# A change to a kernel

A Trainium2 kernel in Tile. Each change is traced through the code before it is run; then its result is given, and at the end why.

## The inputs

From the reference program:

~~~python
D_MODEL = 2048
BATCH = 1
SEQ = 512
DEPTH = 2
N_MIXERS = 2
N_ATTN_LAYERS = (DEPTH + 1) // 2
N_RWKV_LAYERS = DEPTH // 2
N_VRES_LAYERS = max(N_RWKV_LAYERS - 1, 0)
DA_HEAD_DIM = 128
DA_VALUE_DIM = 2 * DA_HEAD_DIM
DA_HEADS = D_MODEL // DA_VALUE_DIM
DA_WIDTH = DA_HEADS * DA_VALUE_DIM
DA_IN_COLS = 4 * DA_WIDTH
ROPE_THETA = 10000.0
Q_BLOCK = 128
RW_HEAD_DIM = 64
RW_HEADS = D_MODEL // RW_HEAD_DIM
RW_WIDTH = RW_HEADS * RW_HEAD_DIM
DECAY_RANK = max(32, int(round(1.8 * D_MODEL ** 0.5 / 32)) * 32)
ICLR_RANK = max(32, int(round(1.8 * D_MODEL ** 0.5 / 32)) * 32)
VRES_RANK = max(32, int(round(1.3 * D_MODEL ** 0.5 / 32)) * 32)
RW_IN_COLS = 4 * RW_WIDTH + DECAY_RANK + ICLR_RANK
RW_SPLITS = [RW_WIDTH, 2 * RW_WIDTH, 3 * RW_WIDTH, 4 * RW_WIDTH, 4 * RW_WIDTH + DECAY_RANK]
GN_EPS = 64e-5
NORM_EPS = 1e-6
kernel_name = "hybrid_diffattn_rwkv7_interleaved"
F32 = jnp.float32
~~~

The reference program's inputs, by name, type and shape:

~~~text
x: float32 [1, 512, 2048]
positions: int32 [1, 512]
norm_w: float32 [2, 2048]
da_w_in: float32 [1, 2048, 8192]
da_q_gain: float32 [1, 128]
da_k_gain: float32 [1, 128]
da_lam_q1: float32 [1, 128]
da_lam_k1: float32 [1, 128]
da_lam_q2: float32 [1, 128]
da_lam_k2: float32 [1, 128]
da_subln_w: float32 [1, 256]
da_w_out: float32 [1, 2048, 2048]
rw_w_in: float32 [1, 2048, 8384]
rw_mu: float32 [1, 8384]
rw_w0: float32 [1, 2048]
rw_decay_up: float32 [1, 96, 2048]
rw_a0: float32 [1, 2048]
rw_iclr_up: float32 [1, 96, 2048]
rw_k_k: float32 [1, 2048]
rw_k_a: float32 [1, 2048]
rw_r_k: float32 [1, 32, 64]
rw_gn_w: float32 [1, 2048]
rw_gn_b: float32 [1, 2048]
rw_w_out: float32 [1, 2048, 2048]
rw_vres_down: float32 [0, 2048, 64]
rw_vres_mu: float32 [0, 64]
rw_v0: float32 [0, 2048]
rw_vres_up: float32 [0, 64, 2048]
~~~

## The kernel

This version passes the check below. Parts that the changes do not touch are left out, as marked.

~~~python
import math
from contextlib import ExitStack
import numpy as np
import concourse.bacc as _bacc
import concourse.bass as bass
import concourse.tile as tile
from concourse import mybir
from concourse._compat import with_exitstack
from concourse.bass_utils import run_bass_kernel_spmd
from concourse.masks import make_identity
F32 = mybir.dt.float32
F32R = mybir.dt.float32r
# ... lines 13 to 19 left out
P = 128
D = 2048
T = 512
KT = D // P
NT = T // P
NH = 8
# ... lines 26 to 52 left out
def load_w(g, raw, part, k0, ks, queue=None):
    w, c = part
    with g.tc.issue_after(g.last) if g.last and not queue else ExitStack():
        ld = (queue or g.nc.sync).dma_start(out=raw[:, ks.start : ks.stop], in_=w[c][:, k0 + ks.start : k0 + ks.stop])
    g.last = ld.ins if g.last and not queue else g.last
    return ld.ins
def add_w(g, raw, part, k0):
    w, c = part
    return g.nc.gpsimd.dma_start(out=raw[:], in_=w[c][:, k0 : k0 + KG], accum_op=ALU.add).ins
@urgent
def split_w(g, parts, kg, cols, k0, raw=None, fine=False, turn=None):
    nc = g.nc
    if raw is None:
        raw = g.wraw.tile([P, kg, cols], F32, name="wraw", tag="wraw")
        if turn:
            g.fetch(k0, kg)
        load_w(g, raw, parts, k0, slice(0, kg))
    hi = g.wh.tile([P, kg, cols], F32R, name="wh", tag="wh")
    lo = g.wl.tile([P, kg, cols], F32R, name="wl", tag="wl")
    for ks in [slice(k, k + 1) for k in range(kg)] if fine else [slice(0, kg)]:
        k = k0 + ks.start
# ... lines 74 to 91 left out
class Chain:
    def __init__(self, g, steps, delay=0):
        self.steps, self.wait = steps, delay
        g.chains.append(self)
    def step(self, g):
        with g.tc.high_priority(offset=SCAN):
            self.wait = next(self.steps, None)
        for on, done in enumerate((g.state, g.copied)):
            if done and g.later and g.later[0][0] == on:
                with g.tc.issue_after(done.ins):
# ... lines 102 to 117 left out
def unit_tok(g, aH, aL, parts, cols, npp=NT, more=None, late=True, turn=None, behind=None):
# ... lines 119 to 121 left out
    KG = 1024 // cols
    m = None
    for k0 in range(0, KT, KG):
        raw, fine = g.first.pop(0) if g.first else (None, False)
        wh, wl = split_w(g, parts, KG, cols, k0, raw, fine, turn)
        by_k = fine or more and late and k0 + KG == KT
        order = [(k, t) for k in range(KG) for t in range(NT)] if by_k else \
                [(k, t) for t in range(NT) for k in range(KG)]
        for i, (k, t) in enumerate(order):
            if more and i in (0, 2, 4):
                more(k0 + (k + 1 + i % 4 // 2 if by_k else KG + i // 2), m)
            kk = k0 + k
            s = slice(t * P, (t + 1) * P)
            with g.tc.issue_after(behind) if behind and not m else ExitStack():
                m = mm3(nc, pts[t][:, :cols], aH[kk][:, s], aL[kk][:, s], wh[:, k, :], wl[:, k, :],
                        kk == 0, kk == KT - 1, g)
    return pts
def rope_tables(g, aps):
# ... lines 140 to 143 left out
    rows = g.work.tile([P, 4, P], F32, name="ropein", tag="a", bufs=1)
# ... lines 145 to 148 left out
    inv = rows[:, 2, 0:64]
# ... lines 150 to 167 left out
    for i, nm in enumerate(("da_q_gain", "da_k_gain")):
        gn = rows[:, i]
# ... lines 170 to 176 left out
def lambda_full(g, aps):
# ... lines 178 to 180 left out
    for i in (1, 2):
# ... lines 182 to 186 left out
        nc.vector.reduce_sum(s[:], a[:], AX.X)
        nc.scalar.activation(s[:], s[:], AF.Exp)
        e.append(s)
# ... lines 190 to 192 left out
def copy_out(g, dst, ps):
    with g.tc.high_priority(offset=AHEAD):
        for d, p in zip(dst, ps):
            m = g.nc.scalar.copy(d, p[:])
    return m.ins
def head_qk(g, t1s, sq, ts):
    nc, w = g.nc, g.work
    n, at = len(ts), slice(ts[0], ts[-1] + 1)
    ss = g.small.tile([P, n, 4], F32, name="ss", tag="ss")
    rr = g.small.tile([P, n, 4], F32, name="rr", tag="rr")
    for i, t in enumerate(ts):
# ... lines 204 to 213 left out
        nc.vector.reduce_sum(ss[:, i, :], squares[:].rearrange("p (c d) -> p c d", c=4), AX.X)
# ... lines 215 to 240 left out
def head_vg(g, h, vg, G):
    nc, w = g.nc, g.work
    V = w.tile([P, NT, 256], F32R, name="V", tag="V", bufs=1)
    VL = w.tile([P, NT, 256], F32R, name="VL", tag="VL", bufs=1)
# ... lines 245 to 252 left out
    g.gated = ta.ins, gd.ins
    return V, VL, G
def attention(g, h, qkT, qkL, sq, V, VL, G, gap, rows=None, keys=()):
    nc, w = g.nc, g.work
    last, due = [], []
    blocks = [Ctx() for _ in range(NT)]
    def scores(t):
        b, N = blocks[t], (t + 1) * P
# ... lines 261 to 264 left out
        for c in range(2):
            s = g.ps.tile([P, 512], F32, name="sc", tag="pa", bufs=2)
            ts = slice(t * P, (t + 1) * P)
            mm3(nc, s[:, :N], qkT[:, c, ts], qkL[:, c, ts], qkT[:, 2 + c, 0:N], qkL[:, 2 + c, 0:N], True, True)
            nc.vector.tensor_tensor_reduce(
                out=s[:, :N], in0=s[:, :N], in1=g.mask[:, (NT - 1 - t) * P :], scale=1.0, scalar=NEG,
# ... lines 271 to 274 left out
            nc.scalar.activation(p_[:, :N], s[:, :N], AF.Exp, bias=nb[:, c : c + 1],
                                 scale=sq[:, t, c : c + 1], accum_out=sm[:, c : c + 1])
            pr.append(p_)
# ... lines 278 to 282 left out
        nc.vector.scalar_tensor_tensor(b.a[:, :N], pr[1][:, :N], rho[:], pr[0][:, :N], ALU.mult, ALU.add)
    def turn(t):
        b, N = blocks[t], (t + 1) * P
# ... lines 286 to 288 left out
        b.at = w.tile([P, 512], F32R, name="at", tag="at", bufs=1)
        b.al = w.tile([P, 512], F32R, name="al", tag="al", bufs=1)
        nc.scalar.copy(b.at[:, :N], pt[:, :N])
        nc.vector.tensor_sub(b.al[:, :N], pt[:, :N], b.at[:, :N].bitcast(F32))
# ... lines 293 to 309 left out
    def turn_y(t):
# ... lines 311 to 315 left out
        if rows is None:
            if h == NH - 2:
                if t == 0:
                    last.append(w.tile([P, NT, 2, 2, P], F32R, name="yT", tag="sA2", bufs=1))
                hi, lo = last[0][:, t, 0], last[0][:, t, 1]
# ... lines 321 to 329 left out
            due.append((1, ts, lo))
# ... lines 331 to 333 left out
        if t == 0:
            last.extend([[g.hp.tile([P, T], F32R, name=n, tag=n) for n in ("hH", "hL")] for _ in range(2)])
        for c, (hh, hl) in enumerate(last):
# ... lines 337 to 362 left out
    if rows is not None:
        rows += last
# ... lines 365 to 371 left out
def split_rows(g, src, tags, bufs, n=KT, late=KT, behind=()):
    out = []
    for k in range(n):
        yr = g.work.tile([P, T], F32, name="yr", tag=tags[k % len(tags)], bufs=bufs)
        g.nc.sync.dma_start(out=yr[:], in_=src[k * P : (k + 1) * P, :])
        with ExitStack() as after:
            for ins in behind if k >= late else ():
                after.enter_context(g.tc.issue_after(ins))
            out.append(split_row(g, yr[:]))
    return out
NH4 = 8
KG = 2
def input_sums(g, pairs, late):
    nc, w = g.nc, g.work
    if not late:
# ... lines 387 to 397 left out
        g.sums = {"S1": parts("sA", "sA2"), "S2": parts("sB", "sB2"),
                  "S4": parts("dd0H", "dd0L", "dd1H", "dd1L", "sC2"),
                  "S3": [(g.hH[k][:, 256:512], g.hL[k][:, 256:512]) for k in range(NH4)]}
    def put(nm, k, o, scale=1.0):
        hi, lo = g.sums[nm][k]
# ... lines 403 to 410 left out
    for k in range(NH4):
        (a, b), (c, d) = [(pairs[k][:, i, 0:256], pairs[k][:, i, 256:512]) for i in range(2)]
        if late:
            with g.tc.high_priority(offset=SCAN if k < 2 else 0):
                put("S3", k, a, norm(k))
# ... lines 416 to 418 left out
        put("S1", k, d)
        mixed(d, a, minus[:, k : k + 1], ALU.add)
        put("S2", k, d)
        nc.vector.scalar_tensor_tensor(c, c, norm(k + NH4), d, ALU.mult, ALU.add)
        put("S4", k, c)
        nc.vector.tensor_sub(a, a, b)
def first_tiles(g, aps, h):
    g.Ts = [g.work.tile([P, KG, 512], F32, name="T" + "abcd"[i], tag="T" + "abcd"[i], bufs=1) for i in range(NH4 // KG)]
    for i, t in enumerate(g.Ts):
        load_w(g, t, qk_cols(aps, h), i * KG, slice(0, KG))
def take(g, acc, ps, op=ALU.add, of=None):
    with g.tc.high_priority(offset=SCAN):
        for a, p, o in zip(acc, ps, of or acc):
            g.nc.vector.tensor_tensor(out=a, in0=o, in1=p[:], op=op)
def unit_head(g, aps, h, t1s, sq, turned):
    nc = g.nc
    c1, c2 = qk_cols(aps, h), vg_cols(aps, h)
    acc1 = g.work.tile([P, 2, 512], F32, name="acc1", tag="acc1", bufs=1)
    acc = [None, None, acc1[:, 0], acc1[:, 1]]
    q = [t[:] for t in t1s]
    N = NH4 // KG
    last = h == NH - 1
    def pair():
        return [g.pp.tile([P, 512], F32, name="pp", tag="pp") for _ in range(2)]
    def load(i, k0, parts):
        pool, tag, bufs = (g.work, "Te", 1) if i == N - 1 else (g.wraw, "wraw", 3)
        raw = pool.tile([P, KG, 512], F32, name="wraw", tag=tag, bufs=bufs)
        g.loaded = load_w(g, raw, parts, k0 + i * KG, slice(0, KG))
        return raw
    def split(raw):
        return split_w(g, None, KG, 512, 0, raw)
    def block(k0, t0):
        return lambda k, t: [x[k0 + k][:, t0 + t * P : t0 + (t + 1) * P] for x in (g.hH, g.hL)]
    def form(nm, i):
        return lambda k, t: [x[:, t * P : (t + 1) * P] for x in g.sums[nm][i * KG + k]]
    def products(out, lhs, raw, start=False, end=False):
        wt = split(raw)
        for t in range(2):
            first = start
            for lo in range(2):
                for k in range(KG):
                    for x in lhs(k, t)[: 2 - lo]:
                        m = nc.tensor.matmul(out[t][:], x, wt[lo][:, k, :], start=first, stop=end and lo == 1 and k == KG - 1,
# ... lines 462 to 464 left out
    def all_groups(out, lhs, raw, start=False, end=False, then=None, also=None):
        added = None
        for i in range(N):
            r = raw(i)
            products(out, lhs(i), r, start and i == 0, end and i == N - 1)
            adds = [(r, then, i)] if then else []
            if also:
                adds += [(also[n], (c2, 0), n) for n in ((0,), (), (), (1, 2, 3))[i]]
            for x, k0, n in adds:
                with g.tc.issue_after(added) if added else ExitStack():
                    added = add_w(g, x, k0[0], k0[1] + n * KG)
    def s4(out, keep, start=False, end=False):
        def raw(i):
            keep.append(load(i, NH4, c2))
            if last and i == 0:
                g.reloaded = g.loaded
            return keep[-1]
        all_groups(out, lambda i: form("S4", i), raw, start, end, None if last else (c2, 0))
    chained = lambda i: g.Ts[i]
    y = pair()
    all_groups(y, lambda i: block(NH4 + i * KG, 0), lambda i: load(i, NH4, c1), True, True)
    copy_out(g, q[:2], y)
    y = pair()
    all_groups(y, lambda i: block(i * KG, 0), chained, True, False, (c2, 0))
    take(g, q[:2], y)
    X = pair()
    all_groups(X, lambda i: form("S1", i), chained, True, last, (c2, NH4))
    copy_out(g, acc[2:], X)
    b22 = []
    if last:
        b22 += [load(i, NH4, c2) for i in range(N)]
    else:
        s4(X, b22, end=True)
        G, acc[:2] = gates(g)
        copy_out(g, acc[:2], X)
    all_groups(y, lambda i: form("S2", i), chained, then=(c1, NH4), also=last and b22)
    if last:
        G, acc[:2] = gates(g)
    take(g, acc[:2], y, ALU.subtract, acc[2:] if last else None)
    def square():
        X = pair()
        all_groups(X, lambda i: block(NH4 + i * KG, 256), chained, True, True)
        return X
    def third():
        for i in range(N):
            products(y, form("S3", i), b22[i], end=i == N - 1)
        take(g, acc[2:], y, ALU.subtract)
    head_qk(g, t1s, sq, [0, 1])
    if last:
        copy_out(g, q[2:], square())
        third()
        take(g, q[2:], y)
        head_qk(g, t1s, sq, [2, 3])
        turned()
        X = pair()
        s4(X, [], True, True)
        take(g, acc[:2], X)
        return head_vg(g, h, acc, G)
    turned()
    third()
    copy_out(g, q[2:], y)
    values = head_vg(g, h, acc, G)
    X = square()
    first_tiles(g, aps, h + 1)
    take(g, q[2:], X)
    head_qk(g, t1s, sq, [2, 3])
    return values
class Rows:
    def __init__(self, pairs, i):
        self.pairs, self.i = pairs, i
    def __getitem__(self, k):
# ... lines 536 to 544 stand in the diff
                    nc.vector.tensor_add(r[:, k], *(x[:].bitcast(F32) for x in src[k0 + k]))
        else:
            with g.tc.issue_after(g.begun):
                nc.gpsimd.dma_start(out=r, in_=src[k0 * P : (k0 + KG) * P, :].rearrange("(k p) t -> p k t", p=P))
    (a, b), (c, d) = [(r[:, :, 0:256], r[:, :, 256:512]) for r in rows]
    out = {}
    for nm, o, x, y, op in (("S1", d, b, d, ALU.subtract), ("S3", b, a, b, ALU.subtract),
                            ("S2", d, d, a, ALU.subtract), ("S4", c, c, d, ALU.add)):
        with g.tc.issue_after(g.rowsplit):
            nc.vector.tensor_tensor(out=o, in0=x, in1=y, op=op)
        tags = homes[i][nm]
        n = KG if len(tags) < 2 * KG else 1
        if len(tags) == 1:
            pool, t, m = tags[0]
            both = pool.tile([P, 2, n, 256], F32R, name="f" + nm, tag=t, bufs=m)
            at = [both[:, 0], both[:, 1]]
        else:
            at = [pool.tile([P, n, 256], F32R, name="f" + nm, tag=t, bufs=m)[:] for pool, t, m in tags]
        out[nm] = []
        for x in range(KG // n):
            hi, lo, v = at[2 * x], at[2 * x + 1], o[:, x * n : (x + 1) * n]
            nc.scalar.copy(hi, v)
# ... lines 567 to 573 stand in the diff
            for t in range(2):
                aH, aL = lhs(k, t)
                mm3(nc, out[t][:], aH, aL, wt[0][:, k, :], wt[1][:, k, :], first and k == 0, end and k == KG - 1,
                    g, True)
    def block(k0, t0):
        return lambda k, t: [x[:, t0 + t * P : t0 + (t + 1) * P] for x in rows[k0 + k]]
    def prod(out, i, form, raw, first=False, end=False):
# ... lines 581 to 592 stand in the diff
    def take(nm, ps, op=ALU.add):
# ... lines 594 to 633 stand in the diff
    take("22", X, ALU.subtract)
    done("22")
    take("21", X)
    for i in range(N):
        if i == last and begin:
            begin(g.m)
        prod(z, i, "22", Ts[i], i == 0, i == last)
    take("21", z)
    done("21")
def loader(g, w, homes):
    homes = list(homes)
    def load(k0, c):
        homes.append(homes.pop(0))
        pool, tag, bufs = homes[-1]
        raw = pool.tile([P, KG, 512], F32, name="wraw", tag=tag, bufs=bufs)
        load_w(g, raw, (w, c), k0, slice(0, KG))
        return raw
    return load
def flat(t):
    n = "abc"[: len(t.shape) - 1]
    n = " ".join(n)
    return t[:].rearrange(f"p {n} -> p ({n})").rearrange("p (k c) -> p k c", k=KG)
def layer0(g, aps):
    nc, tc = g.nc, g.tc
    lx = ExitStack()
    g.lc = lx.enter_context(tc.tile_pool(name="lc0", bufs=1))
    with ExitStack() as cx:
        g.work = cx.enter_context(tc.tile_pool(name="work", bufs=2))
        t1_tile = lambda: g.work.tile([P, 512], F32, name="t1", tag="t1", bufs=4)
        pairs = [g.work.tile([P, 2, T], F32, name="pair", tag=tag, bufs=1)
                 for tag in ("acc1", "G", "V", "VL", "Ta", "Tb", "Tc", "Td")]
        xT = [p[:, i] for i in range(2) for p in pairs]
        ss = g.const.tile([P, NT], F32, name="ss0")
        def load_x(k, n):
            for k in range(k, k + n):
                with tc.issue_after(g.last) if g.last else ExitStack():
                    g.last = nc.sync.dma_start(out=xT[k], in_=aps["xT"][:, k]).ins
        def load_first(k0, ks, queue=None):
            return load_w(g, g.first[k0 // 2][0], qk_cols(aps, 0), k0, ks, queue)
# ... lines 673 to 678 left out
        with tc.high_priority(offset=AHEAD):
            g.first += [(g.wraw.tile([P, 2, 512], F32, name="wraw", tag="wraw"), i == 0) for i in range(3)]
# ... lines 681 to 684 left out
            g.last = load_w(g, g.first[0][0], qk_cols(aps, 0), 0, slice(0, 1), nc.sync)
            warmed = warm_up(10)
            on = g.small.tile([P, 1], F32, name="on", tag="so")
# ... lines 688 to 699 left out
        def turn(n, a, d):
            for k in range(len(g.hH), len(g.hH) + n):
                with tc.high_priority(offset=AHEAD), tc.issue_after(a), tc.issue_after(d):
                    g.made.append(make_h(g, xT[k], k))
        qk0 = unit_tok(g, g.hH, g.hL, qk_cols(aps, 0), 512, turn=turn, behind=warmed)
        g.last = None
# ... lines 706 to 721 left out
        nc.vector.reduce_sum(ss[:], sc[:], AX.X)
# ... lines 723 to 740 left out
        before = None
        for h in range(NH):
# ... lines 743 to 755 left out
            else:
# ... lines 757 to 759 left out
                input_sums(g, pairs, False)
# ... lines 761 to 767 left out
                input_sums(g, pairs, True)
# ... lines 769 to 774 left out
        rows = []
        for k in range(KT - 2):
            rows.append([g.hp.tile([P, T], F32R, name=n, tag=n) for n in ("hH", "hL")])
            for x, d in zip(rows[k], g.ys):
                with tc.issue_after(g.reloaded):
                    loaded = nc.sync.dma_start(out=x[:].bitcast(F32), in_=d[k * P : (k + 1) * P, :]).ins
        ch = Chain(g, attention(g, h, *before, 20, rows, rest), 16)
        def all_rows(n, _):
            if n >= KT - 1:
                ch.finish(g)
        yH, yL = Rows(rows, 0), Rows(rows, 1)
        g.ssx = g.const.tile([P, NT, 4], F32, name="ssx")
        g.hH, g.hL, xs = [], [], []
        def new_x(cb):
# ... lines 789 to 792 left out
            xs.append(xq)
# ... lines 794 to 800 left out
        sums = []
        one = lambda *tags: [(g.const if t[:2] == "dd" else g.work, t, {"t1": 4, "th": 2, "gs": 2}.get(t, 1))
                             for t in tags]
        homes = ({"S1": one("dd0H", "dd0L"), "S2": one("VL"), "S4": one("t1", "t1"), "S3": one("t1", "t1")},
                 {"S1": one("Td"), "S2": one("sA2"), "S4": one("acc1"), "S3": one("Ta")},
                 {"S1": one("at", "al"), "S2": one("sC2"), "S4": one("dd1H", "dd1L"),
                  "S3": one("Tc")})
        def all_sums(n, _):
            if n >= 4 * len(sums) + 2 and len(sums) < NS // KG:
                frow = g.work.tile([P, 2, KG, 512], F32, name="frow", tag=("qkT", "qkL")[len(sums) % 2],
                                   bufs=1)
                sums.append(sum_forms(g, rows, len(sums), [frow[:, i] for i in range(2)], homes))
# ... lines 813 to 820 left out
        acc = {nm: [xq[c][:, 2 * t + i, :] for i in range(2)] for nm, (t, c) in PLACES.items()}
        def done(nm):
# ... lines 823 to 825 left out
        def banks(i):
            if i < 2:
                return [g.pp.tile([P, 512], F32, name="pp", tag="pp") for _ in range(2)]
            return [g.ps.tile([P, 512], F32, name="z", tag="pa", bufs=2) for _ in range(2)]
        T2 = g.work.tile([P, KG, 512], F32, name="T2", tag="Tb", bufs=1)
        load = loader(g, aps["da_w_out"], ((g.wraw, "wraw", 3), (g.work, "V", 1), (g.wraw, "wraw", 3),
                                              (g.work, "G", 1), (g.wraw, "wraw", 3)))
# ... lines 833 to 836 left out
        def normalise(half):
            with tc.high_priority(offset=SOLVE if half.start else 0):
                nc.vector.reduce_sum(ss[:, half], g.ssx[:, half], AX.X)
# ... lines 840 to 844 left out
        def more_h(n, m):
            for k in range(len(g.hH), min(n, KT)):
# ... lines 847 to 853 left out
                with tc.high_priority(offset=AHEAD):
                    make_h(g, ps[:], KT + k)
        def half_h(k, half, m, bank=(g.ps, "pa", 2)):
# ... lines 857 to 865 left out
            for i in range(2):
                with tc.high_priority(offset=AHEAD if half else SOLVE):
                    make_h(g, ps[:, 256 * i : 256 * i + 256], KT + k + i, k + i, half)
        def begin(m):
# ... lines 870 to 875 left out
        seven(g, aps["da_w_out"], load, rows, sums, 2, 3, acc, [flat(g.C), flat(g.S), T2], banks, done, begin)
# ... lines 877 to 879 left out
        def products(k, wt, s, m):
            for c in range(2):
                wh, wl = [x[:, k % 4, c * RK : (c + 1) * RK] for x in wt]
                m = mm3(nc, pts[c][:RK, s], wh, wl, g.hH[k][:, s], g.hL[k][:, s],
                        k == 0 and s.start == 0, k == KT - 1, g, True)
            return m
        m, wts = g.m, []
        turns = [(k, half) for half in range(2) for k in range(0, KT // 2, 2)]
        for i, (k, half) in enumerate(turns):
            if 0 < i < len(turns) - 1:
                half_h(*turns[i + 1], m)
            elif i:
                more_h(KT // 2 + 1, m)
            if half == 0 and k % 4 == 0:
                wts.append(split_w(g, lora, 4, 2 * RK, k))
            for kk in (k, k + 1):
                m = products(kk, wts[kk // 4], slice(256 * half, 256 * half + 256), m)
        for k in range(KT // 2, KT):
            if k % 4 == 0:
                wts.append(split_w(g, lora, 4, 2 * RK, k))
# ... lines 900 to 902 left out
        for i in range(2):
# ... lines 904 to 906 left out
            g.dwda.append(split_act(g, m[:RK, :], g.const, f"dd{i}"))
    lx.close()
def make_h(g, ps, col, k=None, half=None):
    nc = g.nc
    if not half:
        g.hH.append(g.hp.tile([P, T], F32R, name="hH", tag="hH"))
        g.hL.append(g.hp.tile([P, T], F32R, name="hL", tag="hL"))
# ... lines 914 to 919 left out
def split_act(g, src, pool, tag):
    nc = g.nc
    hh = pool.tile(list(src.shape), F32R, name="sH" + tag, tag=tag + "H", bufs=1)
    hl = pool.tile(list(src.shape), F32R, name="sL" + tag, tag=tag + "L", bufs=1)
    nc.scalar.copy(hh[:], src)
    nc.vector.tensor_sub(hl[:], src, hh[:].bitcast(F32))
    return hh, hl
def unit_chan(g, parts, cols, step=P, more=None, behind=(0, None), pts=None):
# ... lines 928 to 930 left out
    KG = 8 if cols == P else 4
    m = None
    for k0 in range(0, KT, KG):
        wh, wl = split_w(g, parts, KG, cols, k0)
        for k, c in [(k, c) for k in range(KG) for c in range(n)]:
            s = slice(c * step, (c + 1) * step)
            kk = k0 + k
            if more and c == 0:
                more(kk + 2, m)
            m = mm3(nc, pts[c][:step, :], wh[:, k, s], wl[:, k, s], g.hH[kk][:], g.hL[kk][:],
                    kk == 0, kk == KT - 1, g)
# ... lines 942 to 945 left out
def shift_mix(g, ps, rows, mu, omu, tag, bufs=2):
    nc, w = g.nc, g.work
    o_ = w.tile([P, T], F32, name="mix" + tag, tag=tag, bufs=bufs)
    nc.scalar.activation(o_[:rows, :], ps[:rows, :], AF.Copy, scale=omu)
    nc.vector.scalar_tensor_tensor(o_[:rows, 1:], ps[:rows, 0 : T - 1], mu, o_[:rows, 1:], ALU.mult, ALU.add)
    return o_
C = 64
NC_ = T // C
HALF = 32
# ... lines 955 to 958 left out
def rwkv_consts(g, aps):
# ... lines 960 to 969 left out
    with g.tc.issue_after(g.gated[1]):
# ... lines 971 to 986 left out
def rwkv_masks(g):
# ... lines 988 to 991 left out
    g.TT = [c.tile([P, NC_, 2, C], F32, name=f"TT{i}") for i in range(2)]
    for TT in g.TT:
        nc.gpsimd.memset(TT[:], 0.0)
    g.hdec = c.tile([P, 1], F32, name="hdec")
    nc.gpsimd.memset(g.hdec[:], -0.5 * DECAY)
    bones = g.work.tile([P, P], F32, name="bones", tag="X", bufs=1)
# ... lines 998 to 1012 left out
def stage1(g, j, k, up):
# ... lines 1014 to 1018 left out
    for i, nm in enumerate(("hw0", "ha0")):
# ... lines 1020 to 1024 left out
        th.append(o)
# ... lines 1026 to 1029 left out
    p.E = w.tile([P, NC_, C + 1], F32, name="E", tag="E", bufs=1)
    p.gam = g.small.tile([P, NC_], F32, name="gam", tag="gam", bufs=3)
    p.AR = w.tile([P, NC_, 2, C], F32, name="AR", tag="AR", bufs=3)
    p.BK = w.tile([P, NC_, 2, C], F32, name="BK", tag="BK", bufs=1)
# ... lines 1034 to 1039 left out
    def exponentials():
        nc.scalar.activation(p.E[:, :, 0], m[:], AF.Exp, scale=-1.0)
        nc.scalar.activation(p.E[:, :, 1:], l[:], AF.Exp)
        nc.scalar.activation(l[:], l[:], AF.Exp, scale=-1.0)
        nc.scalar.activation(p.f[:], tha[:], AF.Identity, bias=col("omka"), scale=col("hka"))
    def queries():
        nc.vector.tensor_mul(p.f[:], p.f[:], k[:])
        nc.vector.scalar_tensor_tensor(p.AR[:, :, 0, :], ch(k[:]), col("nkk"), p.E[:, :, 0:C], ALU.mult, ALU.mult)
        nc.vector.tensor_mul(l[:], ch(k[:]), l[:])
    def scales():
        for i in range(2):
            nc.scalar.activation(p.BK[:, :, i, :], ch(tha[:]), AF.Identity, bias=col(f"bk_b{i}"),
                                 scale=col(f"bk_s{i}"))
    def keys():
        nc.vector.tensor_mul(p.BK[:], p.BK[:], l[:, :, None, :].to_broadcast([P, NC_, 2, C]))
        p.k2 = w.tile([P, T], F32, name="k2", tag="k2", bufs=1)
        nc.scalar.activation(p.k2[:], k[:], AF.Square, scale=col("kk"))
# ... lines 1057 to 1060 left out
def stage2(g, j, r, p):
# ... lines 1062 to 1065 left out
    with g.tc.high_priority(offset=2 * SOLVE if 0 < j <= LAG else 0):
        nc.vector.tensor_mul(p.AR[:, :, 1, :], r[:].rearrange("p (c t) -> p c t", c=NC_), p.E[:, :, 1:])
    nc.vector.scalar_tensor_tensor(r[:], r[:], col("hrk"), p.f[:], ALU.mult, ALU.mult)
    p.rf = r
def gram(g, j, p, before):
    nc, w, BK = g.nc, g.work, p.BK
    ps = g.ps.tile([P, 512], F32, name="pt", tag="pa", bufs=1)
    for t in range(NT):
        nc.tensor.matmul(ps[t * 32 : t * 32 + 32, :P], g.ones[:, C - 16 : C + 16].bitcast(F32),
                         p.k2[:, t * P : (t + 1) * P], start=True, stop=True, tile_position=(0, t * 32))
    ss = w.tile([P, P], F32, name="ssl", tag="ssl", bufs=1)
    with g.tc.high_priority(offset=SOLVE):
# ... lines 1078 to 1082 left out
    p.G = w.tile([P, NC_, 2, 2, C], F32, name="G1", tag="G1", bufs=2)
    p.BKT = w.tile([P, NC_, P], F32, name="BKT", tag="BKT", bufs=2)
    halves = []
    for c0, tag in ((0, "pb"), (4, "pc")):
        gp = [g.ps.tile([P, 512], F32, name="gp", tag=tag, bufs=2) for _ in range(2)]
        halves.append((c0, gp))
        for i in range(4):
            for h, r_ in ((0, slice(0, C)), (1, slice(C, P))):
                m = nc.tensor.matmul(gp[h][:, i * P : (i + 1) * P], BK[r_, c0 + i, :, :], p.AR[r_, c0 + i, :, :],
# ... lines 1092 to 1098 left out
    with g.tc.high_priority(offset=SOLVE if j == D // P - 1 else 0):
# ... lines 1100 to 1112 left out
def turn_keys(g, p, c0):
    nc = g.nc
    ps = g.ps.tile([P, 512], F32, name="pt", tag="pb", bufs=2)
    for i in range(4):
        nc.tensor.transpose(ps[:, i * P : (i + 1) * P], p.BK[:, c0 + i].rearrange("p s t -> p (s t)"), g.ident[:])
    nc.scalar.copy(p.BKT[:, c0 : c0 + 4], ps[:].rearrange("p (c k) -> p c k", c=4))
@ahead(SOLVE)
def t_solve(g, j, p, split):
    nc, w = g.nc, g.work
    NQ = HALF // NG
    LT = w.tile([P, HALF + 1, HALF], F32, name="LT", tag="LT", bufs=1)
    Tm = w.tile([P, NQ, HALF], F32, name="Tm", tag="Tm", bufs=1)
    tmp = w.tile([P, NQ * HALF], F32, name="tmpl", tag="tmpl", bufs=1)
    for i in range(NG):
        ld = nc.gpsimd.dma_start(out=LT[i * 32 : i * 32 + 32], in_=g.ltd[j % 2].rearrange("b h c s t -> (b h c) s t"))
    n2 = LT[:, HALF, :]
    nc.vector.tensor_scalar(n2, n2, 1e-24, None, ALU.max)
    nc.vector.reciprocal(n2, n2)
    nc.gpsimd.memset(Tm[:], 0.0)
    tf = Tm[:].rearrange("p q t -> p (q t)")
    for i in range(NG):
        nc.gpsimd.memset(tf[i * 32 : i * 32 + 32, i :: HALF + NG], 1.0)
    def steps(a, b):
        for i in range(a, b):
            n, s = HALF - 1 - i, i // NG + 1
            tt = tmp[:, : n * s].rearrange("p (a b) -> p a b", a=s)
            nc.vector.scalar_tensor_tensor(tt, LT[:, i : i + 1, i + 1 :].to_broadcast([P, s, n]), n2[:, i : i + 1],
                                           Tm[:, 0:s, i : i + 1].to_broadcast([P, s, n]), ALU.mult, ALU.mult)
            nc.vector.tensor_add(Tm[:, 0:s, i + 1 :], Tm[:, 0:s, i + 1 :], tt)
    def parts():
        for a, b in zip(PARTS, PARTS[1:]):
            with g.tc.high_priority(offset=SOLVE), g.tc.issue_after(g.state.ins) if a and split else ExitStack():
                steps(a, b)
                if b == HALF - 1:
                    g.solved = nc.vector.tensor_mul(Tm[:], Tm[:], n2[:, None, :].to_broadcast([P, NQ, HALF])).ins
                    nc.sync.dma_start(out=g.td[j % 2].rearrange("q l t -> l q t"), in_=Tm[:])
# ... lines 1149 to 1155 left out
def t_combine(g, j, p, lead):
    nc, w, TT = g.nc, g.work, g.TT[j % 2]
    for h in range(2):
        for half in range(2):
            o, l0 = half * HALF, half * 16 + h * NC_
            g.blocks = nc.sync.dma_start(
                out=TT[h * C + o : h * C + o + HALF, :, h, o : o + HALF],
                in_=g.td[j % 2].rearrange("q (g l) t -> (q g) l t", g=NG)[:, l0 : l0 + NC_, :]).ins
    T1 = w.tile([P, NC_, HALF], F32, name="T1", tag="T1", bufs=1)
    X = w.tile([P, NC_, HALF], F32, name="X", tag="X", bufs=1)
    px = g.ps.tile([P, 512], F32, name="px", tag="pd", bufs=1)
    yield lead
    for h in range(2):
        r_ = slice(h * C, h * C + C)
        with g.tc.issue_after(g.centred) if g.centred else ExitStack():
            nc.vector.transpose(T1[r_], TT[r_, :, h, 0:HALF])
    yield GAP_T
    N = NC_ * HALF
    blocks = [(h, h * C, slice(h * C, h * C + HALF), slice(h * C + HALF, h * C + C)) for h in range(2)]
    for c in range(NC_):
        for h, b0, lo, hi in blocks:
            nc.tensor.matmul(px[hi, c * HALF : (c + 1) * HALF], p.G[lo, c, 0, h, HALF:C], T1[lo, c, :],
                             start=True, stop=True, tile_position=(b0, b0 + HALF))
    for _, _, _, hi in blocks:
        g.lower = nc.scalar.copy(X[hi], px[hi, :N].rearrange("p (c s) -> p c s", c=NC_)).ins
# ... lines 1181 to 1185 left out
    for c in range(NC_):
        for h, b0, lo, hi in blocks:
            nc.tensor.matmul(px[lo, N + c * HALF : N + (c + 1) * HALF], X[hi, c, :], TT[hi, c, h, HALF:C],
                             start=True, stop=True, tile_position=(b0 + HALF, b0))
    for h, b0, lo, _ in blocks:
        nc.scalar.copy(TT[lo, :, h, HALF:C], px[lo, N:].rearrange("p (c s) -> p c s", c=NC_))
    yield GAP_T
def stage_v(g, j, p, vps):
    nc, w = g.nc, g.work
    col = lambda n: g.prm[n][:, j : j + 1]
    ps = g.ps.tile([P, 512], F32, name="pt", tag="pd", bufs=1)
    sum_channels(g, ps[:], g.ones[:], p.rfs)
    v = shift_mix(g, vps, P, *mus(g, 2, j), "v", 1)
    p.y = w.tile([P, T], F32, name="y", tag="y", bufs=4)
    with g.tc.high_priority(offset=2 * SOLVE if 0 < j <= LAG else 0):
        nc.vector.tensor_mul(p.y[:], ps[:], v[:])
    nc.scalar.activation(p.y[:], p.y[:], AF.Identity, bias=col("hgb"))
    p.v = v
def turn_values(g, p):
    nc, w, v = g.nc, g.work, p.v
    p.VS = w.tile([P, NC_, 2, C], F32, name="VS", tag="VS", bufs=2)
    ps = g.ps.tile([P, 512], F32, name="pt", tag="pd", bufs=1)
    for t in range(NT):
        nc.tensor.transpose(ps[:, t * P : (t + 1) * P], v[:, t * P : (t + 1) * P], g.ident[:])
    pv = ps[:].rearrange("p (t h n) -> p t h n", t=NT, h=2)
    for h in range(2):
        for par in range(2):
            nc.scalar.copy(p.VS[(1 - h) * C : (2 - h) * C, par : NC_ : 2, h, :], pv[par * C : par * C + C, :, h, :])
def gate(g, j, gps, tag="v", later=None):
    nc, w = g.nc, g.work
    gt = shift_mix(g, gps, P, *mus(g, 3, j), tag, 1)
    th = w.tile([P, T], F32, name="thg", tag="thg", bufs=1)
    nc.scalar.activation(th[:], gt[:], AF.Tanh, scale=0.5)
    def weighted():
        with g.tc.issue_after(g.solved) if later else ExitStack():
# ... lines 1221 to 1230 stand in the diff
    def steps():
        yield from t_combine(g, j, p, lead)
        yield from scan_pair(g, j, p, gap, gap_s, dict(others))
    p.chain = Chain(g, steps(), delay)
    return p.chain
def scan_pair(g, j, p, gap, gap_s, others):
    nc, w, VS = g.nc, g.work, p.VS
    both = lambda ap: ap.rearrange("p h n -> p (h n)")
    p.SA = w.tile([P, NC_ - 1, C], F32, name="SA", tag="SA", bufs=1)
    for h, r_ in HEADS:
        g.begun = nc.gpsimd.memset(VS[r_, 0, h, :], 0.0).ins
    for c in range(NC_):
        sm = g.ps.tile([P, 512], F32, name="sm", tag="pa", bufs=1)
        nc.tensor.matmul(sm[:, 0:P], both(p.G[:, c, 0]), both(VS[:, c]), start=True, stop=True)
        rhs = w.tile([P, C], F32, name="rhs", tag="rhs", bufs=2)
        for h, r_ in HEADS:
            nc.scalar.copy(rhs[r_, :], sm[r_, h * C : h * C + C])
        if c:
            for h, r_ in HEADS:
                nc.gpsimd.tensor_copy(p.SA[r_, c - 1, :], VS[r_, c, h, :])
        if 0 < c < NC_ - 1:
            Sg = w.tile([P, C], F32, name="Sg", tag="Sg", bufs=2)
            nc.gpsimd.tensor_scalar(Sg[:], p.SA[:, c - 1, :], p.gam[:, c : c + 1], None, ALU.mult)
        yield gap
        nc.tensor.matmul(sm[:, P : P + C], both(g.TT[j % 2][:, c]), rhs[:], start=True, stop=True)
        for h, r_ in HEADS:
            g.copied = nc.scalar.copy(VS[r_, c, h, :], sm[r_, P : P + C])
# ... lines 1258 to 1261 left out
        nc.tensor.matmul(sm[:, o : o + P], p.BKT[:, c, :], both(VS[:, c]), start=True, stop=True)
# ... lines 1263 to 1286 left out
def centre(g, p):
    nc, w, Y = g.nc, g.work, p.Y
    s1 = g.small.tile([P, NT, 2], F32, name="s1", tag="s1", bufs=3)
    p.yc = w.tile([P, 2 * NT, C], F32, name="yc", tag="yc", bufs=1)
    for h in range(2):
        yg = Y[h][:, : NT * C].rearrange("p (t n) -> p t n", t=NT)
        nc.vector.reduce_sum(s1[:, :, h], yg, AX.X)
        nc.vector.tensor_scalar(s1[:, :, h], s1[:, :, h], 1.0 / C, None, ALU.mult)
        c = nc.vector.tensor_sub(p.yc[:, h::2, :], yg, s1[:, :, h : h + 1].to_broadcast([P, NT, C]))
    g.centred = c.ins
def group_norm(g, j, p):
    p.chain.finish(g)
    nc, w, yc = g.nc, g.work, p.yc
    NG = 2 * NT
    sq = w.tile([P, NG, C], F32, name="ysq", tag="ysq", bufs=1)
    nc.scalar.activation(sq[:], yc[:], AF.Square)
    var = g.small.tile([P, NG], F32, name="var", tag="var", bufs=3)
    nc.vector.reduce_sum(var[:], sq[:], AX.X)
# ... lines 1305 to 1307 left out
    nc.vector.tensor_mul(yc[:], yc[:], rs[:, :, None].to_broadcast([P, NG, C]))
def finish_y(g, j, p, bank=("pd", 1)):
    nc, yc = g.nc, p.yc
    ps = g.ps.tile([P, 512], F32, name="pt", tag=bank[0], bufs=bank[1])
    for t in range(NT):
        nc.tensor.transpose(ps[:, t * P : (t + 1) * P], yc[:, 2 * t : 2 * t + 2, :].rearrange("p h n -> p (h n)"),
                            g.ident[:])
    nc.vector.scalar_tensor_tensor(p.y[:], ps[:], g.prm["hgw"][:, j : j + 1], p.y[:], ALU.mult, ALU.add)
def layer1(g, aps):
    nc, tc = g.nc, g.tc
    with ExitStack() as cx:
        g.lc = cx.enter_context(tc.tile_pool(name="lc1", bufs=1))
        g.work = cx.enter_context(tc.tile_pool(name="work1", bufs=2))
        rwkv_masks(g)
        w = g.work
        pairs = []
        def proj(i, j, **k):
            return unit_chan(g, (aps["rw_w_in"], i * KT + j), P, **k)[0]
        def begin(j):
            c0 = j * P
            u = g.wraw.tile([RK, 2, P], F32, name="upw", tag="wraw")
# ... lines 1329 to 1331 left out
            pairs.append(stage1(g, j, shift_mix(g, proj(1, j), P, *mus(g, 1, j), "k", 1), up))
# ... lines 1333 to 1337 left out
        def weigh():
            for i, weighted in weights:
                gated(g, i, pairs[i], weighted())
            weights.clear()
        begin(0)
        r = receptances(0)
        for j in range(D // P):
            p = pairs[j]
            if j:
                others = [(0, lambda p=p: turn_keys(g, p, 0)), (1, lambda p=p: turn_keys(g, p, 4)),
                          (2, lambda p=p: turn_values(g, p))]
                if j > LAG + 1:
                    others[0] = (0, lambda p=p, i=j - 2: (turn_keys(g, p, 0), finish_y(g, i, pairs[i])))
                elif j > 1:
                    others.append((3, lambda i=j - 2: finish_y(g, i, pairs[i])))
# ... lines 1353 to 1357 left out
                chain(g, j - 1, pairs[j - 1], 5, *gaps, others, leads.get(j, GAP_D - GAP_T)).step(g)
            stage2(g, j, r, p)
            normed = j > LAG + 1 and pairs[j - 2].chain.wait is None
            if normed:
                group_norm(g, j - 2, pairs[j - 2])
            def behind(m, j=j, p=p, normed=normed):
                if j > 1:
                    pairs[j - 2].chain.finish(g)
                with tc.issue_after(m.ins):
                    gram(g, j, p, j > LAG + 1 and pairs[j - 1].chain)
                with tc.issue_after(g.lower) if normed else ExitStack():
                    p.rfs = split_act(g, p.rf[:], w, "x")
                mask_gram(g, p, 0)
                loaded = t_solve(g, j, p, LAG < j < D // P - 1)
                with tc.issue_after(loaded):
                    mask_gram(g, p, 1)
                if j > 1 and not normed:
                    group_norm(g, j - 2, pairs[j - 2])
            stage_v(g, j, p, proj(2, j, behind=(18, behind)))
            if j == 0:
                turn_keys(g, p, 0)
                turn_keys(g, p, 4)
                turn_values(g, p)
            if j == 1:
                first = gate_of(0, "g0")
            if j + 1 < D // P:
                begin(j + 1)
            if j > LAG:
                weights.append((j - LAG, gate(g, j - LAG, proj(3, j - LAG), later=True)))
            if j + 1 < D // P:
                r = receptances(j + 1)
            weigh()
            if j == LAG:
                gated(g, 0, pairs[0], first)
        chain(g, j, p, 24, 5, 5, lead=24)
        gps = proj(3, j - 1)
        group_norm(g, j - 1, pairs[j - 1])
        gts = [gate(g, j - 1, gps)]
# ... lines 1396 to 1402 stand in the diff
            if n >= 4 and len(rows) == KT - 2:
                rows.append(split_row(g, gts[0][:]))
# ... lines 1405 to 1425 stand in the diff
            pts = unit_tok(g, yH, yL, (aps["rw_w_out"], cb), 512, 2, more=(all_rows, all_sums)[cb],
                           late=cb == 0)
            for t in range(NT):
                if not cb:
                    xr = w.tile([P, 512], F32, name="xr1", tag=("r", "k", "th0", "th1")[t], bufs=1)
                elif t % 2 == 0:
                    xr = wide = w.tile([P, 2, 512], F32, name="xr1", tag="AR", bufs=3)
                xr = wide[:, t % 2, :] if cb else xr
                with tc.issue_after(g.blocks):
                    nc.sync.dma_start(out=xr[:], in_=g.xd[t * P : (t + 1) * P, cs])
                nc.vector.tensor_add(xr[:], xr[:], pts[t][:])
                nc.scalar.dma_start(out=aps["out"][t * P : (t + 1) * P, cs], in_=xr[:])
        acc = {}
        for nm in ("11", "21", "22", "12"):
            t, c = PLACES[nm]
            a = w.tile([P, 2, 512], F32, name="acc", tag="AR", bufs=3)
            nc.sync.dma_start(out=a[:], in_=g.xd[t * 256 : t * 256 + 256, 1024 + c * 512 : 1536 + c * 512].rearrange(
                "(t p) c -> p t c", p=P))
            acc[nm] = [a[:, i, :] for i in range(2)]
        def done(nm):
            t, c = PLACES[nm]
            for i, a in enumerate(acc[nm]):
                r0 = (2 * t + i) * P
                nc.scalar.dma_start(out=aps["out"][r0 : r0 + P, 1024 + c * 512 : 1536 + c * 512], in_=a)
        def banks(i):
# ... lines 1451 to 1460 stand in the diff
    g.nc, g.tc = nc, tc
    g.last, g.first, g.centred = None, [], None
    g.chains, g.later, g.state, g.copied = [], [], None, None
    g.const = ctx.enter_context(tc.tile_pool(name="const", bufs=1))
    g.hp = ctx.enter_context(tc.tile_pool(name="hp", bufs=16))
    g.wraw = ctx.enter_context(tc.tile_pool(name="wrawp", bufs=3))
    g.wh = ctx.enter_context(tc.tile_pool(name="whp", bufs=2))
    g.wl = ctx.enter_context(tc.tile_pool(name="wlp", bufs=2))
    g.small = ctx.enter_context(tc.tile_pool(name="small", bufs=2))
    dr = ctx.enter_context(tc.tile_pool(name="dr", bufs=1, space=DRAM))
    g.ys = [dr.tile([D - 256, T], F32, name=f"ys{i}") for i in range(2)]
    g.yd2 = dr.tile([D, T], F32, name="yd2")
    g.xd = aps["x1"] if "x1" in aps else dr.tile([T, D], F32, name="xd")
    g.ltd = dr.tile([2, 2, 2, NC_, HALF + 1, HALF], F32, name="ltd")
    g.td = dr.tile([2, HALF // NG, P, HALF], F32, name="td")
    g.ident = g.const.tile([P, P], F32, name="ident")
    make_identity(nc, g.ident)
    for n, layer in ((4, layer0), (2, layer1)):
        with tc.tile_pool(name="pp", bufs=n, space=PSUM) as g.pp, \
                tc.tile_pool(name="ps", bufs=1, space=PSUM) as g.ps:
            layer(g, aps)
_INS = ["x", "positions", "norm_w", "da_w_in", "da_q_gain", "da_k_gain", "da_lam_q1", "da_lam_k1", "da_lam_q2",
        "da_lam_k2", "da_subln_w", "da_w_out", "rw_w_in", "rw_decay_up", "rw_iclr_up", "rw_w_out"]
_COLS = ["rw_w0", "rw_a0", "rw_k_k", "rw_k_a", "rw_r_k", "rw_gn_w", "rw_gn_b"]
def blocks(w, n):
    return np.ascontiguousarray(w.reshape(KT, P, -1, n).transpose(2, 1, 0, 3))
def columns(x, n=P):
    return np.ascontiguousarray(x.reshape(-1, n).T)
def kernel(**inputs):
    nc = _bacc.Bacc("TRN2", target_bir_lowering=False, num_devices=1, dynamic_dma_scratch_size=2048)
    arrays, aps = {}, {}
# ... lines 1492 to 1494 left out
    given["xT"] = np.ascontiguousarray(given["x"][0].T.reshape(KT, P, T).transpose(1, 0, 2))
# ... lines 1496 to 1502 left out
    for n in ("da_w_out", "rw_w_out"):
        given[n] = blocks(given[n][0], 512)
    for n, a in given.items():
        arrays[f"in_{n}_dram"] = a
        aps[n] = nc.dram_tensor(f"in_{n}_dram", a.shape, mybir.dt.from_np(a.dtype), kind="ExternalInput").ap()
    aps["out"] = nc.dram_tensor("out_0_dram", (T, D), F32, kind="ExternalOutput").ap()
# ... lines 1509 to 1512 left out
~~~

## The check

Each version is built for the chip and then run in the instruction-level simulator with its race detector on. The run must end, and the outputs must be finite and agree with the reference within bounds. A version can fail by a data race, a semaphore race, a deadlock, NaN or inf, wrong values, a read of memory that it has not written, or a refusal by the build. The simulator fills memory that was never written with NaN and refuses most reads of bytes that still belong to an earlier tile. Tile gives a tile its slot at its first write; tiles of one tag take their slots in the order in which the code first writes them, while other ready work may be reordered; a deadlock over slots is found when the kernel is built. The race detector takes semaphore waits and drains, with what follows from them, as order. Queue order serves between TensorE's matmuls and transposes, except in the row-tile case below; on another engine it does not order a compute instruction's write after an earlier compute instruction's read, whatever the distance. It also counts as data races, when nothing orders them, two engines on one PSUM bank and 32-partition quadrant, reads included; two matmuls from different row tiles of one tiling mode into one bank and quadrant; and two Pool instructions in which different Q7 cores both read or both write the same 16 partitions, the cores being counted from each operand's start partition. A wait on an engine's compute instruction covers its earlier compute instructions. Most reads of SBUF or PSUM bytes last written under another tensor's name are refused, padding included.

## Change 1, to the kernel above

~~~diff
--- before.py
+++ after.py
@@ -536,9 +536,9 @@
         return self.pairs[k][self.i]
 NS = 6
 PLACES = {"11": (0, 0), "12": (0, 1), "21": (1, 0), "22": (1, 1)}
-def sum_forms(g, src, i, rows, homes):
-    nc = g.nc
-    for r, k0 in zip(rows, (i * KG, NS + i * KG)):
+def sum_forms(g, src, i, rows, homes, ns=NS):
+    nc = g.nc
+    for r, k0 in zip(rows, (i * KG, ns + i * KG)):
         if isinstance(src, list):
             for k in range(KG):
                 with g.tc.issue_after(g.rowsplit):
@@ -567,7 +567,7 @@
             nc.vector.tensor_sub(lo, v, hi.bitcast(F32))
             out[nm] += [(hi[:, k], lo[:, k]) for k in range(n)]
     return out
-def seven(g, w, load, rows, sums, c1, c2, acc, Ts, banks, done, begin=None):
+def seven(g, w, load, rows, sums, c1, c2, acc, Ts, banks, done, begin=None, ns=NS):
     nc = g.nc
     def products(out, lhs, wt, first, end):
         for k in range(KG):
@@ -581,12 +581,12 @@
         wt = split_w(g, None, KG, 512, 0, raw)
         if form in PLACES:
             t, kb = PLACES[form]
-            lhs = block(kb * NS + i * KG, t * 256)
+            lhs = block(kb * ns + i * KG, t * 256)
         else:
             lhs = lambda k, t: [x[:, t * P : (t + 1) * P] for x in sums[i][form][k]]
         products(out, lhs, wt, first, end)
     def plain(i, c, *outs):
-        k0 = 2 * NS + i * KG
+        k0 = 2 * ns + i * KG
         wt = split_w(g, None, KG, 512, 0, load(k0, c))
         for out, t0, first, end in outs:
             products(out, block(k0, t0), wt, first, end)
@@ -594,40 +594,46 @@
         with g.tc.high_priority(offset=SCAN):
             for t in range(2):
                 nc.vector.tensor_tensor(out=acc[nm][t], in0=acc[nm][t], in1=ps[t][:], op=op)
-    N = NS // KG
+    N = ns // KG
     last = N - 1
-    X, y, z = banks(0), banks(1), banks(2)
+    whole = 2 * ns == KT
+    X, y, z = banks(0), banks(1), None if whole else banks(2)
     for i in range(N):
         load_w(g, Ts[i], (w, c1), i * KG, slice(0, KG))
         prod(X, i, "11", Ts[i], i == 0, i == last)
         add_w(g, Ts[i], (w, c2), i * KG)
     take("11", X)
     for i in range(N):
-        prod(y, i, "12", load(NS + i * KG, c1), i == 0)
-    plain(0, c1, (y, 0, False, False), (z, 256, True, False))
-    plain(1, c1, (y, 0, False, True), (z, 256, False, True))
+        prod(y, i, "12", load(ns + i * KG, c1), i == 0, whole and i == last)
+    if not whole:
+        plain(0, c1, (y, 0, False, False), (z, 256, True, False))
+        plain(1, c1, (y, 0, False, True), (z, 256, False, True))
     take("11", y)
     done("11")
-    take("21", z)
-    y, z = banks(1), banks(2)
+    if not whole:
+        take("21", z)
+    y, z = banks(1), None if whole else banks(2)
     for i in range(N):
         prod(y, i, "S1", Ts[i], i == 0, i == last)
-        add_w(g, Ts[i], (w, c2), NS + i * KG)
+        add_w(g, Ts[i], (w, c2), ns + i * KG)
     take("22", y)
-    plain(0, c2, (z, 256, True, False), (y, 0, False, False))
+    if not whole:
+        plain(0, c2, (z, 256, True, False), (y, 0, False, False))
     for i in range(N):
         prod(X, i, "S2", Ts[i], end=i == last)
-        add_w(g, Ts[i], (w, c1), NS + i * KG)
+        add_w(g, Ts[i], (w, c1), ns + i * KG)
     take("12", X, ALU.subtract)
     b22 = []
     for i in range(N):
-        b22.append(load(NS + i * KG, c2)[:])
-        prod(y, i, "S4", b22[i])
+        b22.append(load(ns + i * KG, c2)[:])
+        prod(y, i, "S4", b22[i], end=whole and i == last)
         add_w(g, b22[i], (w, c2), i * KG)
-    plain(1, c2, (z, 256, False, True), (y, 0, False, True))
+    if not whole:
+        plain(1, c2, (z, 256, False, True), (y, 0, False, True))
     take("12", y)
     done("12")
-    take("22", z)
+    if not whole:
+        take("22", z)
     z = banks(2)
     for i in range(N):
         prod(X, i, "S3", b22[i], end=i == last)
@@ -1221,10 +1227,8 @@
             nc.vector.scalar_tensor_tensor(gt[:], th[:], 1.0, gt[:], ALU.add, ALU.mult)
         return gt
     return weighted if later else weighted()
-def gated(g, j, p, gt, last=False):
+def gated(g, j, p, gt):
     g.nc.vector.tensor_mul(gt[:], gt[:], p.y[:])
-    if last:
-        return
     g.nc.gpsimd.dma_start(out=g.yd2[j * P : (j + 1) * P, :], in_=gt[:])
 HEADS = ((0, slice(0, C)), (1, slice(C, P)))
 def chain(g, j, p, delay, gap, gap_s, others=(), lead=GAP_D - GAP_T):
@@ -1396,7 +1400,7 @@
         def last_but_one(m):
             with tc.issue_after(m.ins):
                 finish_y(g, j - 1, pairs[j - 1], ("pc", 2))
-                gated(g, j - 1, pairs[j - 1], gts[0], True)
+                gated(g, j - 1, pairs[j - 1], gts[0])
         gts.append(gate(g, j, proj(3, j, behind=(15, last_but_one)), "E"))
         rows = split_rows(g, g.yd2, ("r", "k", "th0", "th1", "l", "f", "xH", "xL"), 1, j - 1)
         def all_rows(n, _):
@@ -1405,21 +1409,22 @@
             if n >= KT - 2 and len(rows) == KT - 1:
                 group_norm(g, j, p)
                 finish_y(g, j, p)
-                gated(g, j, p, gts[1], True)
+                gated(g, j, p, gts[1])
                 rows.append(split_row(g, gts[1][:]))
         sums = []
         one = lambda *tags: [(w, t, {"BKT": 2, "VS": 2, "y": 4}.get(t, 1)) for t in tags]
         homes = ({"S1": one("BKT"), "S2": one("BKT"), "S4": one("l", "f"), "S3": one("y", "y")},
                  {"S1": one("VS"), "S2": one("VS"), "S4": one("xH", "xL"), "S3": one("y", "y")},
-                 {"S1": one("th0", "th1"), "S2": one("r", "k"), "S4": one("E", "thg"), "S3": one("yc", "v")})
+                 {"S1": one("th0", "th1"), "S2": one("r", "k"), "S4": one("E", "thg"), "S3": one("yc", "v")},
+                 {"S1": one("n0"), "S2": one("n1"), "S4": one("X", "T1", "Tm", "n2"), "S3": one("g0", "k2")})
         def all_sums(n, _):
-            if n >= 4 * len(sums) + 2 and len(sums) < NS // KG:
+            if n >= 4 * len(sums) + 2 and len(sums) < KT // (2 * KG):
                 if sums:
                     both = w.tile([P, 2, KG, 512], F32, name="frow", tag="G1", bufs=2)
                     frow = [both[:, i] for i in range(2)]
                 else:
                     frow = [w.tile([P, KG, 512], F32, name="frow", tag=t, bufs=1)[:] for t in ("LT", "BK")]
-                sums.append(sum_forms(g, g.yd2, len(sums), frow, homes))
+                sums.append(sum_forms(g, g.yd2, len(sums), frow, homes, KT // 2))
         yH, yL = Rows(rows, 0), Rows(rows, 1)
         for cb in range(2):
             cs = slice(cb * 512, (cb + 1) * 512)
@@ -1451,10 +1456,9 @@
             if i == 0:
                 return [g.pp.tile([P, 512], F32, name="pp", tag="pp") for _ in range(2)]
             return [g.ps.tile([P, 512], F32, name="pt", tag=("pb", "pc")[i - 1], bufs=2) for _ in range(2)]
-        Ts = [flat(x) for x in g.TT] + [w.tile([P, KG, 512], F32, name="T2", tag="BK", bufs=1)]
-        load = loader(g, aps["rw_w_out"], ((g.wraw, "wraw", 3), (w, "G1", 2), (g.wraw, "wraw", 3), (w, "LT", 1),
-                                              (g.wraw, "wraw", 3), (w, "G1", 2)))
-        seven(g, aps["rw_w_out"], load, rows, sums, 2, 3, acc, Ts, banks, done)
+        Ts = [flat(x) for x in g.TT] + [w.tile([P, KG, 512], F32, name="T2", tag=t, bufs=n) for t, n in (("BK", 1), ("LT", 1))]
+        load = loader(g, aps["rw_w_out"], [(w, "G1", 2) if i in (1, 4) else (g.wraw, "wraw", 3) for i in range(8)])
+        seven(g, aps["rw_w_out"], load, rows, sums, 2, 3, acc, Ts, banks, done, ns=KT // 2)
 @with_exitstack
 def body(ctx, tc, nc, aps):
     g = Ctx()
~~~

### Trace

1. The hunks in order.
 - `sum_forms` gains `ns=NS`, used in the second row block `ns + i * KG`.
 - `seven` gains `ns`; `block(kb * ns + ...)`, `plain` and every load or add index use it. With `whole = 2 * ns == KT`, the `plain` calls and the takes of the early z are skipped, and `banks(2)` is taken only before S3.
 - `gated` loses `last`, so rows 14 and 15 also go to `g.yd2` on the Pool DMA queue. Two callers drop `True`.
 - Layer 1 `homes` gets a fourth entry with tags n0, n1, X, T1, Tm, n2, g0, k2. `all_sums` runs to 4 sums and passes `KT // 2`.
 - `Ts` gets a fourth tile on tag "LT". The loader has eight homes on wraw and G1. `seven` is called with `ns=8`.

2. Does layer 0 change? Its calls use the default ns=6, so `whole` is 12 == 16, false. `X, y, z = banks(0), banks(1), None if whole else banks(2)` parses with the conditional only on the third item, so the banks are taken in the old order. Every `end` reduces to its old value. Layer 0 is unaltered.

3. Trips of `all_sums` in layer 1. For cb=1, `unit_tok` has KG = 1024//512 = 2 and `late=False`, so `more` gets k0+2, k0+3, k0+4. The threshold is `4 * len(sums) + 2`. Sum 0 comes at n=2 (k0=0), sum 1 at n=6 (k0=2), sum 2 at n=10 (k0=6), sum 3 at n=14 (k0=10). All four exist before `seven` reads `sums[i]` for i=0..3, and `homes[3]` exists.

4. Who writes the rows that the sums read? Sum i reads row blocks 2i, 2i+1 and 8+2i, 8+2i+1. Sum 3 reads 6, 7, 14, 15. Blocks 14 and 15 were not stored before, because `if last: return` cut them off. Now `gated(g, j - 1, pairs[j - 1], gts[0])` and `gated(g, j, p, gts[1])` store them. Both calls are traced no later than cb=0, through `last_but_one` and `all_rows`, and `yd2` is a tile of pool `dr`, so the later read waits for the DMA. The Trainium skill's DMA page says one queue does not order such a pair and that the completion semaphore does; Tile emits that wait. This closes on every schedule.

5. Do the new stores clash with `split_row(g, gts[0][:])`? The store reads gt, and the split is given gt as its source. gts[1] sits on tag "E", which sum 2's S4 reuses; that tile's first write waits for the release, which includes the store. The store needs only gt, so there is no cycle.

6. The frow tiles. Sum 0 uses LT and BK. Sums 1, 2 and 3 use G1, `bufs=2`, 2·2·512·4 = 8 KiB, equal to `p.G` at 8·2·2·64·4. Sum 3 takes the slot of sum 1, which is free once sum 1's forms have been split. That needs only its own home tags, whose earlier users come earlier in the code.

7. The shapes of `homes[3]`. S1 and S2 have one tag: `[P, 2, 2, 256]`, 4 KiB, on n0 and n1. S3 has two tags, n=2: `[P, 2, 256]`, 2 KiB, on g0 (a mix tile of 2 KiB, if `gate_of` passes its tag on) and k2 (2 KiB). S4 has four tags, `len(tags) < 2 * KG` is 4 < 4, false, so n=1 and each tile is 1 KiB. X and T1 are 8·32·4 = 1 KiB; Tm is 32/NG·32·4, 1 KiB for NG=4. The loop `for x in range(KG // n)` makes two trips with at[0], at[1], then at[2], at[3], and `out` gets one pair each trip, so `sums[3]["S4"]` has two entries. Each hi is written by `scalar.copy`, each lo by `tensor_sub`, before any matmul reads it.

8. Are n0, n1 and n2 new tags? No printed line has them. If new, they add 9 KiB per partition. The known large items of layer 1 are hp 64 KiB, wraw 12, wh and wl 16, TT 8, `dd` about 8, and work1 somewhere near 95. That is near 205 KiB against 224 less a 2 KiB scratch. The total cannot be formed because constants are left out, but the growth seems to fit. It remains a residual risk.

9. Loader slots. `homes.append(homes.pop(0))` uses home 0 first. "12" loads take wraw, G1, wraw, wraw. The b22 loads take homes 4 to 7: G1, wraw, wraw, wraw. All four b22 live until S3: one G1 slot of two, and three wraw slots of three. Could anything else ask for wraw meanwhile? `split_w` is given `raw`, so it allocates none, and with `whole` no `plain` load occurs. The b22 loads wait only for the "12" products, which come earlier. No slot cycle.

10. `Ts`. `T2` on LT is 2·512·4 = 4096 bytes in a slot of 33·32·4 = 4224. It and the BK tile follow frow 0, released after sum 0. `flat(g.TT)` gives [P, 2, 512], last read by the last two chains, one tile each; Tile waits. The loop over N=4 indexes `Ts[0..3]`, all present.

11. The accumulation groups, ns=8.
 - X: "11" starts at i=0 and stops at 3, then S2 and S3 accumulate.
 - y: "12" starts at 0 and now stops at 3 by `whole and i == last`. The second y starts at S1, stops, is taken into "22", continues in S4 without start, and stops at S4's last trip.
 - z: first taken before S3; "22" starts at 0 and stops at 3.
 The Trainium skill's PSUM page says a matmul without `first_mm` adds where the bit is set; each continuing group is alone in its bank, so its bits survive the read. Each take reads its tile before the later matmul writes; Tile serialises one bank between engines.

12. Is the algebra complete without `plain`? "11" covers blocks 0 to 7 and "12" blocks 8 to 15, through `block(8 + i * 2, 0)`. "22" reads blocks 8 to 15 at tokens 256 on. Ts goes c1 at i·2, + c2 at i·2, + c2 at 8+i·2, + c1 at 8+i·2; b22 is c2 at 8+i·2, then + c2 at i·2. These are the old seven products with 6 replaced by 8. The remainder of the inner dimension is now 16 − 16 = 0, so the takes dropped carried only that remainder. `rows` has 14 + 2 = 16 entries, so `rows[15]` exists.

13. `acc` on AR: two `wide` tiles, then 11, 21, 22, 12 over three slots. Tile "12" takes the slot of "11", freed by `done("11")`, which still comes before the first take of "12". The "11" products need none of "12". No cycle.

14. The riskiest new access is sum 3's read of yd2 blocks 14 and 15; it is closed by `g.nc.gpsimd.dma_start(out=g.yd2[j * P : (j + 1) * P, :], in_=gt[:])`, now unconditional and traced earlier. What remains is space for n0, n1 and n2 and tag users on left-out lines, where a build refusal would be the first failure. The forecast is a pass.

Verdict before the run: it passes the check (chance of passing: 80 in 100).

### Result

The version passed the check. It also gave the right result on a Trainium2 chip.

## Why change 1 passed

A near version deadlocked:

~~~text
DeadlockException: Deadlock detected!
Tile T2_21226 (needed by I-21285, InstDMACopy from kernel.py::56) is waiting for a slot of tag 'BKT' of pool 'work1' (bufs=2); all of that tag's slots are held by fS1_20883, fS2_20892.
Tile wraw_21580 (needed by I-21581, InstDMACopy from kernel.py::56) is waiting for a slot of tag 'G1' of pool 'work1' (bufs=2); all of that tag's slots are held by wraw_21323, wraw_21542.
Tile wraw_21561 (needed by I-21562, InstDMACopy from kernel.py::56) is waiting for a slot of tag 'wraw' (without tag= or offset=, a tile's tag is its name) of pool 'wrawp' (bufs=3); all of that tag's slots are held by wraw_21305, wraw_21341, wraw_21523.
[cut]
~~~

From that version to this one:

~~~diff
--- before.py
+++ after.py
@@ -1457,7 +1457,6 @@
                 return [g.pp.tile([P, 512], F32, name="pp", tag="pp") for _ in range(2)]
             return [g.ps.tile([P, 512], F32, name="pt", tag=("pb", "pc")[i - 1], bufs=2) for _ in range(2)]
-        Ts = [flat(x) for x in g.TT] + [w.tile([P, KG, 512], F32, name="T2", tag=t, bufs=n) for t, n in (("BK", 1), ("BKT", 2))]
-        load = loader(g, aps["rw_w_out"], ((g.wraw, "wraw", 3), (w, "G1", 2), (g.wraw, "wraw", 3), (w, "LT", 1),
-                                              (g.wraw, "wraw", 3), (w, "G1", 2)))
+        Ts = [flat(x) for x in g.TT] + [w.tile([P, KG, 512], F32, name="T2", tag=t, bufs=n) for t, n in (("BK", 1), ("LT", 1))]
+        load = loader(g, aps["rw_w_out"], [(w, "G1", 2) if i in (1, 4) else (g.wraw, "wraw", 3) for i in range(8)])
         seven(g, aps["rw_w_out"], load, rows, sums, 2, 3, acc, Ts, banks, done, ns=KT // 2)
 @with_exitstack
~~~

The easiest place to break was the fourth tile of `Ts`, which must be filled during the "11" loop and lives through the "22" products. In the near version it sat on tag BKT with two slots. `homes[0]` gives that tag to the S1 and S2 forms of sum 0, and those are read only after "11".

The message says T2_21226 waits for BKT, held by fS1_20883 and fS2_20892. The first release needs `prod(y, i, "S1", Ts[i], ...)` at i=0. That product needs a `wh` slot, and `split_w` for the "11" product of `Ts[3]` writes that tag earlier in the code. This last link is likely; the message does not name it. The rule that decides is the stated one: tiles of one tag are first written in code order, and a tile waits for a slot.

Here `("LT", 1)` replaces BKT. No entry of `homes` uses LT; its previous holder is frow of sum 0, read only while that sum is formed, before `seven`. The loader gives LT up too, so no load waits behind the long-lived T2. Its eight homes put loads 1 and 4 on G1 and the last three on wraw. The message's G1 and wraw waits are likely followers.

The trace in hindsight. Step 10 decided it: T2 on LT follows frow 0, released after sum 0, and 4096 bytes fit a slot of 4224. Step 9's loader count is also right: three wraw slots and one G1 slot hold b22. Two steps overstate a detail without harm. Step 1 says that every load or add index uses `ns`, but those of the first block stay `i * KG`, as step 12 lists them. Step 9 says that the b22 loads wait only for the "12" products, but the one on G1 can take the second slot of that tag, which a frow of the sums held before. The result settles the doubt of step 8 about space for n0, n1 and n2, which rested on left-out lines and a guess of 95 KiB for work1. It does not show g0's earlier size, on which step 7 is conditional, since a tag's slots are sized to its largest tile. Step 10 did not set the `Ts` tags against those in `homes`, the clash the near version shows.

To carry over. When a longer-lived operand tile is put on a reused tag, check that enough earlier holders of that tag are last read before the new tile's first use to leave it a slot, and that any later load in the same phase that is queued on that tag still finds a slot.
